# Splitting the last token pair's contribution to the MoE gather table into two column ranges, with a second PSUM bank, relocated scratch tiles and renumbered table semaphores

A Trainium2 kernel in raw Bass, reviewed for correctness before it was run.

## The reference

~~~python
import jax, jax.numpy as jnp
from jax import lax
import numpy as np
D_MODEL = 1024
BATCH = 1
SEQ = 512
DEPTH = 1
DEC_BATCH = 1
DEC_SEQ = 1024
PAST_LEN = 128
D_MIX = D_MODEL
A_WIDTH = D_MIX // 2
B_WIDTH = D_MIX - A_WIDTH
CHUNK = 128
A_HEADS = 4
A_HEAD_DIM = A_WIDTH // A_HEADS
POOL_WINDOWS = (2, 4, 8, 16)
B_GROUPS = len(POOL_WINDOWS)
B_GROUP_DIM = B_WIDTH // B_GROUPS
N_GROUPS = 4
EXPERTS_PER_GROUP = 8
N_EXPERTS = N_GROUPS * EXPERTS_PER_GROUP
TOP_K = 2
D_EXPERT = D_MODEL // 2
ROW_BLOCK = 128
N_MOD = 6
LN_EPS = 1e-5
ALPHA = (2.0 * DEPTH) ** 0.25
BETA = (8.0 * DEPTH) ** -0.25
kernel_name = "hybrid_sgu_pool_hmoe_encoder"
def layer_norm(x, g, b):
    xf = x.astype(jnp.float32)
    mu = jnp.mean(xf, axis=-1, keepdims=True)
    xc = xf - mu
    var = jnp.mean(xc * xc, axis=-1, keepdims=True)
    return (xc * lax.rsqrt(var + LN_EPS) * g + b).astype(x.dtype)
def multiscale_pool(p):
    bsz, s, _ = p.shape
    pg = p.reshape(bsz, s, B_GROUPS, B_GROUP_DIM).astype(jnp.float32)
    cs = jnp.concatenate([jnp.zeros((bsz, 1, B_GROUPS, B_GROUP_DIM), jnp.float32),
                          jnp.cumsum(pg, axis=1)], axis=1)
    t = jnp.arange(s)
    outs = []
    for g, w in enumerate(POOL_WINDOWS):
        lo = jnp.clip(t - w // 2, 0, s)
        hi = jnp.clip(t + w // 2, 0, s)
        win_sum = cs[:, hi, g] - cs[:, lo, g]
        cnt = (hi - lo).astype(jnp.float32)[None, :, None]
        outs.append(win_sum / cnt - pg[:, :, g])
    return jnp.stack(outs, axis=2).astype(p.dtype)
def token_mixer(h, w_in, v_norm_g, v_norm_b, w_spatial, b_spatial, w_pool, pool_scale, w_out):
    bsz, s, _ = h.shape
    z = h @ w_in
    za = jax.nn.gelu(z[..., :2 * A_WIDTH])
    u = za[..., :A_WIDTH]
    v = layer_norm(za[..., A_WIDTH:], v_norm_g, v_norm_b)
    v = v.reshape(bsz, s // CHUNK, CHUNK, A_HEADS, A_HEAD_DIM)
    v = jnp.einsum('hqp,bnphc->bnqhc', w_spatial, v) + b_spatial.T[:, :, None]
    a_out = u * v.reshape(bsz, s, A_WIDTH)
    pooled = multiscale_pool(z[..., 2 * A_WIDTH:])
    b_out = jnp.einsum('bsgc,gcd->bsgd', pooled, w_pool).reshape(bsz, s, B_WIDTH) * pool_scale
    return jnp.concatenate([a_out, b_out], axis=-1) @ w_out
def grouped_experts(h, e_id, e_w, w_gate_up, w_down):
    t_tok, d = h.shape
    tk = t_tok * TOP_K
    flat_e = e_id.reshape(-1)
    flat_w = e_w.reshape(-1)
    order = jnp.argsort(flat_e)
    sorted_e = flat_e[order]
    sorted_tok = (order // TOP_K).astype(jnp.int32)
    sorted_w = flat_w[order].astype(h.dtype)
    counts = jnp.bincount(flat_e, length=N_EXPERTS)
    padded = (counts + ROW_BLOCK - 1) // ROW_BLOCK * ROW_BLOCK
    seg_start = jnp.cumsum(counts) - counts
    pad_end = jnp.cumsum(padded)
    pad_start = pad_end - padded
    dest = pad_start[sorted_e] + jnp.arange(tk) - seg_start[sorted_e]
    n_blocks = -(-(tk + N_EXPERTS * (ROW_BLOCK - 1)) // ROW_BLOCK)
    rows = n_blocks * ROW_BLOCK
    buf_tok = jnp.full((rows,), t_tok, jnp.int32).at[dest].set(sorted_tok)
    buf_w = jnp.zeros((rows,), h.dtype).at[dest].set(sorted_w)
    block_e = jnp.minimum(jnp.searchsorted(pad_end, jnp.arange(n_blocks) * ROW_BLOCK, side='right'),
                          N_EXPERTS - 1)
    h_pad = jnp.concatenate([h, jnp.zeros((1, d), h.dtype)], axis=0)
    def block_fn(args):
        tok, w, e = args
        xb = h_pad[tok]
        gu = xb @ w_gate_up[e]
        y = (jax.nn.silu(gu[:, :D_EXPERT]) * gu[:, D_EXPERT:]) @ w_down[e]
        return y * w[:, None]
    yb = lax.map(block_fn, (buf_tok.reshape(n_blocks, ROW_BLOCK),
                            buf_w.reshape(n_blocks, ROW_BLOCK), block_e))
    out = jnp.zeros((t_tok + 1, d), h.dtype).at[buf_tok].add(yb.reshape(rows, d))
    return out[:t_tok]
def hierarchical_moe(h, w_route_group, b_route_group, w_route_expert, b_route_expert, w_gate_up, w_down):
    t_tok = h.shape[0]
    g_logits = (h @ w_route_group).astype(jnp.float32) + b_route_group
    g_prob = jax.nn.softmax(g_logits, axis=-1)
    g_idx = jnp.argmax(g_logits, axis=-1)
    g_w = jnp.take_along_axis(g_prob, g_idx[:, None], axis=-1)[:, 0]
    e_logits = (h @ w_route_expert).astype(jnp.float32).reshape(t_tok, N_GROUPS, EXPERTS_PER_GROUP) + b_route_expert
    e_logits = jnp.take_along_axis(e_logits, g_idx[:, None, None], axis=1)[:, 0]
    top_v, top_j = lax.top_k(e_logits, TOP_K)
    e_w = jax.nn.softmax(top_v, axis=-1) * g_w[:, None]
    e_id = g_idx[:, None].astype(jnp.int32) * EXPERTS_PER_GROUP + top_j.astype(jnp.int32)
    return grouped_experts(h, e_id, e_w, w_gate_up, w_down)
def encoder_layer(x, c, w_ada, b_ada, w_in, v_norm_g, v_norm_b, w_spatial, b_spatial, w_pool, pool_scale,
                  w_out, ln1_g, ln1_b, w_route_group, b_route_group, w_route_expert, b_route_expert,
                  w_gate_up, w_down, ln2_g, ln2_b):
    bsz, s, d = x.shape
    mod = (jax.nn.silu(c) @ w_ada + b_ada).reshape(bsz, 1, N_MOD, d)
    sh1, sc1, g1, sh2, sc2, g2 = (mod[:, :, i] for i in range(N_MOD))
    h = x * (1 + sc1) + sh1
    mix = token_mixer(h, w_in, v_norm_g, v_norm_b, w_spatial, b_spatial, w_pool, pool_scale, w_out)
    x = layer_norm(ALPHA * x + g1 * mix, ln1_g, ln1_b)
    h = x * (1 + sc2) + sh2
    y = hierarchical_moe(h.reshape(bsz * s, d), w_route_group, b_route_group, w_route_expert,
                         b_route_expert, w_gate_up, w_down).reshape(bsz, s, d)
    return layer_norm(ALPHA * x + g2 * y, ln2_g, ln2_b)
def trunk(x, c, w_ada, b_ada, w_in, v_norm_g, v_norm_b, w_spatial, b_spatial, w_pool, pool_scale,
          w_out, ln1_g, ln1_b, w_route_group, b_route_group, w_route_expert, b_route_expert,
          w_gate_up, w_down, ln2_g, ln2_b):
    for l in range(DEPTH):
        x = encoder_layer(x, c, w_ada[l], b_ada[l], w_in[l], v_norm_g[l], v_norm_b[l], w_spatial[l],
                          b_spatial[l], w_pool[l], pool_scale[l], w_out[l], ln1_g[l], ln1_b[l],
                          w_route_group[l], b_route_group[l], w_route_expert[l], b_route_expert[l],
                          w_gate_up[l], w_down[l], ln2_g[l], ln2_b[l])
    return x
def setup_inputs(seed: int = 0) -> dict:
    key = jax.random.key(seed)
    ks = jax.random.split(key, 26)
    L = DEPTH
    def nrm(k, shape, s):
        return jax.random.normal(k, shape, jnp.float32) * s
    return {
        "x_prompt": nrm(ks[0], (BATCH, SEQ, D_MODEL), 1.0),
        "x_sample": nrm(ks[1], (DEC_BATCH, DEC_SEQ, D_MODEL), 1.0),
        "c_prompt": nrm(ks[2], (BATCH, D_MODEL), 1.0),
        "c_sample": nrm(ks[3], (DEC_BATCH, D_MODEL), 1.0),
        "w_ada": nrm(ks[4], (L, D_MODEL, N_MOD * D_MODEL), D_MODEL ** -0.5),
        "b_ada": nrm(ks[5], (L, N_MOD * D_MODEL), 0.02),
        "w_in": nrm(ks[6], (L, D_MODEL, 2 * A_WIDTH + B_WIDTH), D_MODEL ** -0.5),
        "v_norm_g": 1.0 + nrm(ks[7], (L, A_WIDTH), 0.02),
        "v_norm_b": nrm(ks[8], (L, A_WIDTH), 0.02),
        "w_spatial": nrm(ks[9], (L, A_HEADS, CHUNK, CHUNK), CHUNK ** -0.5),
        "b_spatial": 1.0 + nrm(ks[10], (L, A_HEADS, CHUNK), 0.1),
        "w_pool": nrm(ks[11], (L, B_GROUPS, B_GROUP_DIM, B_GROUP_DIM), B_GROUP_DIM ** -0.5),
        "pool_scale": 1.0 + nrm(ks[12], (L, B_WIDTH), 0.1),
        "w_out": nrm(ks[13], (L, D_MIX, D_MODEL), BETA * D_MIX ** -0.5),
        "ln1_g": 1.0 + nrm(ks[14], (L, D_MODEL), 0.02),
        "ln1_b": nrm(ks[15], (L, D_MODEL), 0.02),
        "w_route_group": nrm(ks[16], (L, D_MODEL, N_GROUPS), D_MODEL ** -0.5),
        "b_route_group": nrm(ks[17], (L, N_GROUPS), 0.01),
        "w_route_expert": nrm(ks[18], (L, D_MODEL, N_EXPERTS), D_MODEL ** -0.5),
        "b_route_expert": nrm(ks[19], (L, N_GROUPS, EXPERTS_PER_GROUP), 0.01),
        "w_gate_up": nrm(ks[20], (L, N_EXPERTS, D_MODEL, 2 * D_EXPERT), D_MODEL ** -0.5),
        "w_down": nrm(ks[21], (L, N_EXPERTS, D_EXPERT, D_MODEL), BETA * D_EXPERT ** -0.5),
        "ln2_g": 1.0 + nrm(ks[22], (L, D_MODEL), 0.02),
        "ln2_b": nrm(ks[23], (L, D_MODEL), 0.02),
    }
def reference(x_prompt, x_sample, c_prompt, c_sample, w_ada, b_ada, w_in, v_norm_g, v_norm_b, w_spatial,
              b_spatial, w_pool, pool_scale, w_out, ln1_g, ln1_b, w_route_group, b_route_group,
              w_route_expert, b_route_expert, w_gate_up, w_down, ln2_g, ln2_b):
    y_prompt = trunk(x_prompt, c_prompt, w_ada, b_ada, w_in, v_norm_g, v_norm_b, w_spatial, b_spatial,
                     w_pool, pool_scale, w_out, ln1_g, ln1_b, w_route_group, b_route_group,
                     w_route_expert, b_route_expert, w_gate_up, w_down, ln2_g, ln2_b)
    y_sample = trunk(x_sample, c_sample, w_ada, b_ada, w_in, v_norm_g, v_norm_b, w_spatial, b_spatial,
                     w_pool, pool_scale, w_out, ln1_g, ln1_b, w_route_group, b_route_group,
                     w_route_expert, b_route_expert, w_gate_up, w_down, ln2_g, ln2_b)
    return (y_prompt, y_sample)
_drawn_inputs = setup_inputs
def setup_inputs(seed=0):
    import zlib
    import numpy as np
    out = dict(_drawn_inputs(seed))
    spreads = {}
    factors = {'v_norm_g': 5.944,
     'v_norm_b': 8.0,
     'b_route_group': 20.694,
     'b_route_expert': 13.566,
     'ln2_g': 7.961,
     'ln2_b': 8.214,
     'b_spatial': 3.036,
     'pool_scale': 2.76}
    for name, (base, spread) in spreads.items():
        noise = np.random.default_rng([zlib.crc32(name.encode()), seed]).standard_normal(out[name].shape)
        drawn = base * np.exp(spread * noise) if base else spread * noise
        out[name] = __import__('jax').numpy.asarray(drawn.astype(out[name].dtype))
    for name, factor in factors.items():
        out[name] = (out[name] * factor).astype(out[name].dtype)
    return out
~~~

## The kernel before

This version passed the check below.

Parts that the change does not touch are left out, as marked.

~~~python
from contextlib import ExitStack
import concourse.bass as bass
from concourse import mybir
F32 = mybir.dt.float32
F32R = mybir.dt.float32r
I32 = mybir.dt.int32
ACT = mybir.ActivationFunctionType
ALU = mybir.AluOpType
AX = mybir.AxisListType
P = 128
D = 1024
KD = D // P
SEQS = (512, 1024)
T = sum(SEQS)
NT = T // P
SEQ_TILES = ((0, SEQS[0] // P), (SEQS[0] // P, NT))
AW = D // 2
HEADS = 4
WINDOWS = (2, 4, 8, 16)
NG = 4
EPG = 8
NE = NG * EPG
DE = D // 2
KE = DE // P
NMOD = 6
EPS = 1e-5
ALPHA = 2.0 ** 0.25
PAIRS = 2 * T
MAXBLK = (PAIRS + NE * P) // P
TAB = MAXBLK + 2
EBLK = T // P
COLS = NE * EBLK
NO_ROW = 4096.0
FAR = 1e30
ROUND = float(3 * 2 ** 22 * P)
F_SLOTS = 4
F_BANKS = 4
GU_SLOTS = 7
DN_SLOTS = 4
ADA_N = 256
CB = 2 * KD
NCOL = CB + HEADS + len(WINDOWS)
PT = 2 * P
NP = T // PT
FIRST_PAIRS, LAST_PAIRS = (0, 2), (1, 5)
EDGE = 8
HALO = 16
PW = HALO + PT + EDGE
ADA0_SLOTS = 3
WIN_SLOTS = 3
N_OPEN = 2
POINTS = ((0, "k6"), (0, "k7"),
# ... lines 53 to 55 left out
POINT_BANK = {"k6": 6, "k7": 7, "u1": 2, "u3": 3, "p1": 4, "p3": 5}
POINT_ORDER = ("k6", "k7", "u1", "u3", "p1", "p3")
N_LATE = len(POINTS)
Z_AT = (1, 0, 2, 3, 4, 5)
PE_TILES = (NT - 4, NT - 3, NT - 2)
N_AHEAD = 3
N_DIAG = 8
# ... lines 63 to 80 left out
def encoder(nc, ins, outs):
    ctx = ExitStack()
    with ctx:
        names = []
        def sem(name):
            names.append(name)
            return ctx.enter_context(nc.semaphore(name))
# ... lines 88 to 100 left out
        KB = 1024
# ... lines 102 to 214 left out
        iota_c = r.take("iota_c", [P, P])
        iota_b = r.take("iota_b", [P, COLS])
        iota_p = r.take("iota_p", [P, 1])
        tiles128 = r.take("tiles128", [P, EBLK])
        rev = r.take("rev", [P, NE])
        first_row = r.take("first_row", [P, NE])
        vals = r.take("vals", [P, 2, NT])
        both = r.take("both", [P, 2, NE])
        earlier = r.take("earlier", [P, 2, NE])
# ... lines 224 to 232 left out
        slot_r = r.take("slot_r", [P, 2, 2])
        blk_f = r.take("blk_f", [P, 2, 2])
        in_f = r.take("in_f", [P, 2, 2])
        assert r.at <= Z0 + 16 * KB
        r = Region(Z0)
        pick_v = r.take("pick_v", [P, 2, 2, COLS], F32R)
        pick_in = r.take("pick_in", [P, 2, 2, P], F32R)
        assert r.at <= Z0 + 8 * KB
        r = Region(C1)
# ... lines 242 to 256 left out
        act_s = r.take("act_s", [P, DE])
        aT_h = r.take("aT_h", [P, KE, P], F32R)
        aT_l = r.take("aT_l", [P, KE, P], F32R)
        WT0 = r.at
        x0_at = C0 + 17792
        r = Region(x0_at)
        x0T_h = r.take("x0T_h", [P, KD, P], F32R)
        x0T_l = r.take("x0T_l", [P, KD, P], F32R)
        xg0 = r.take("xg0", [P, D])
        assert x0_at >= C1 + 4 * KD * P * 4 and x0_at >= C0 + DN_SLOTS // 2 * 2 * D * 4 and r.at <= C0 + DN_SLOTS * 2 * D * 4
        r = Region(WT0 + 2 * KB)
        y_sb = r.take("y_sb", [P, D])
        g_idx = r.take("g_idx", [P, 1], I32)
        s_idx = r.take("s_idx", [P, 1], I32)
        g_idx0 = r.take("g_idx0", [P, 1], I32)
        table_g = r.take("table_g", [P, COLS], I32)
        table_s = r.take("table_s", [P, COLS], I32)
        assert r.at <= TOP0
        tab_u = Region(r.at - COLS * 4).take("tab_u", [P, COLS])
        r = Region(WT0)
        g_a = r.take("g_a", [P, NT, NG])
        gmax = r.take("gmax", [P, NT])
        gw = r.take("gw", [P, NT])
        ex = r.take("ex", [P, NT])
        den = r.take("den", [P, NT])
        tab_neg = r.take("tab_neg", [P, COLS])
        spare = r.take("spare", [1, 1])
        assert r.at <= WT0 + 2 * KB
        iota_r = Region(r.at - 32 - COLS * 4).take("iota_r", [P, P])
        r = Region(C0)
        diag = r.take("diag", [P, 2, NT, P])
# ... lines 288 to 330 left out
        ps = [ctx.enter_context(nc.psum_tensor(f"bank{b}", [P, 512], F32)) for b in range(8)]
        mod_d = nc.dram_tensor("mod_rows", (2, NMOD * D), F32).ap()
        h2_d = nc.dram_tensor("h2_rows", (1 + T, D), F32).ap()
        x1_d = nc.dram_tensor("x1_rows", (T, D), F32).ap()
        y_d = nc.dram_tensor("y_rows", (PAIRS, D), F32).ap()
# ... lines 336 to 346 left out
        S = {n: sem(n) for n in (
# ... lines 348 to 356 left out
            " res_ready var_ready rstd_ready shift_ready x1_ready x1_stored h2_ready h2_stored h2T_made h2T_copied"
            " logit_made logit_read lT_made lT_copied"
            " rt_consts sel_ready ranked rank_read pick_ready picked tab_ready eid_ready list_pe list_dve w_act"
            " idx_ready gathered0 gathered xgT_made xT_h_made xT_l_made gu_split_h gu_split_l dn_split_h"
# ... lines 361 to 388 left out
        def _(sp):
# ... lines 390 to 578 left out
            for t in range(NT):
                s = t % F_SLOTS
                if t >= F_SLOTS:
                    sp.wait_ge(S["y_summed"], 2 * (t - F_SLOTS + 1))
                for part in ((slice(0, 512), slice(512, D)) if t == 0 else (slice(0, D),)):
                    sp.dma_start(y0[s][:, part], y_d[bass.ds(t * P, P), part]).then_inc(y_loaded[s] if part.start == 0 else S["y_half"], 16)
                    sp.dma_start(y1[s][:, part], y_d[bass.ds(T + t * P, P), part]).then_inc(y_loaded[s] if part.start == 0 else S["y_half"], 16)
# ... lines 586 to 589 left out
        def _(pool):
# ... lines 591 to 614 left out
            def routing_consts():
# ... lines 616 to 620 left out
                nc.gpsimd.affine_select(out=tri[:], in_=tri[:], compare_op=ALU.is_gt, fill=0.0, base=0,
                                        pattern=[[1, P]], channel_multiplier=-1).then_inc(S["rt_consts"], 1)
                for dst, pattern, at, step in ((iota_c[:], [[-1, P]], 0, 0), (iota_b[:], [[P, COLS]], 0, 0), (iota_p[:], [[0, 1]], 0, 1), (tiles128[:], [[P, EBLK]], 0, 0),
                                               (rev[:], [[-1, NE]], NE, 0), (first_row[:], [[T, NE]], 0, 0),
                                               (vals[:, 0, :], [[P, NT]], 1, 1), (vals[:, 1, :], [[-P, NT]], -1, -1)):
                    nc.gpsimd.iota(dst, pattern=pattern, base=at, channel_multiplier=step,
                                   allow_small_or_imprecise_dtypes=True).then_inc(S["rt_consts"], 1)
# ... lines 628 to 642 left out
            for t in range(NT):
                rstd_of(t)
            pool.wait_ge(S["tab_ready"], 1)
            pool.wait_ge(S["h2_stored"], 16 * NT)
            pool.wait_ge(S["x1_ready"], NT)
            def column(i):
                return pool.value_load(block_c[0:1, bass.ds(i, 1)], min_val=0, max_val=COLS - 1)
            def gather_first():
                nc.gpsimd.tensor_copy(g_idx0[:], table_g[:, 0:1]).then_inc(S["idx_ready"], 1)
                pool.wait_ge(S["idx_ready"], 1)
                nc.gpsimd.indirect_dma_start(out=xg0[:], out_offset=None, in_=h2_d,
                                             in_offset=bass.IndirectOffsetOnAxis(ap=g_idx0[:, 0:1], axis=0)).then_inc(S["gathered0"], 16)
            def gather(i):
                if not (isinstance(i, int) and i == 1):
                    pool.wait_ge(S["gathered"], 16 * (i - 1))
                    pool.wait_ge(S["xgT_made"], i)
                nc.gpsimd.tensor_copy(g_idx[:], table_g[:, bass.ds(column(i), 1)]).then_inc(S["idx_ready"], 1)
                pool.wait_ge(S["idx_ready"], i + 1)
                pool.sem_inc(S["pool_carrier"], 1)
                nc.gpsimd.indirect_dma_start(out=xg[:], out_offset=None, in_=h2_d,
                                             in_offset=bass.IndirectOffsetOnAxis(ap=g_idx[:, 0:1], axis=0)).then_inc(S["gathered"], 16)
            def clear_last():
                pool.wait_ge(S["tab_ready"], 2)
                st.done(nc.gpsimd.tensor_copy(s_idx[:], table_s[:, bass.ds(column(last_block), 1)]))
                st.sync()
                nc.gpsimd.indirect_dma_start(out=y_d, out_offset=bass.IndirectOffsetOnAxis(ap=s_idx[:, 0:1], axis=0),
                                             in_=y_sb[:], in_offset=None, bounds_check=PAIRS - 1,
                                             oob_is_err=False).then_inc(S["y_scattered"], 16)
                nc.gpsimd.iota(iota_r[:], pattern=[[1, P]], base=0, channel_multiplier=0,
                               allow_small_or_imprecise_dtypes=True).then_inc(S["rt_consts"], 1)
            def scatter(i):
                pool.wait_ge(S["y_scattered"], 16 * i + 16)
                nc.gpsimd.tensor_copy(s_idx[:], table_s[:, bass.ds(column(i), 1)]).then_inc(S["y_idx"], 1)
                pool.wait_ge(S["y_idx"], i + 1)
                pool.wait_ge(S["y_ready"], i + 2)
                pool.sem_inc(S["pool_carrier"], 1)
                nc.gpsimd.indirect_dma_start(out=y_d, out_offset=bass.IndirectOffsetOnAxis(ap=s_idx[:, 0:1], axis=0),
                                             in_=y_sb[:], in_offset=None, bounds_check=PAIRS - 1,
                                             oob_is_err=False).then_inc(S["y_scattered"], 16)
            gather_first()
            pool.wait_ge(S["eid_ready"], 1)
            gather(1)
            n_blocks = pool.value_load(block_n[0:1, 0:1], min_val=NE, max_val=MAXBLK)
            last_block = pool.value_load(block_n[0:1, 1:2], min_val=NE - 1, max_val=MAXBLK - 1)
            pool.wait_ge(S["g2_row"], 2)
            nc.gpsimd.dma_start(mod_d[:, 5 * D:], g2_rows[:], accum_op=ALU.add).then_inc(S["g2_added"], 16)
            st.done(pool.memset(y_sb[:], 0.0))
            gather(2)
            clear_last()
            gather(3)
            scatter(0)
            with pool.Fori(2, last_block) as i:
                gather(i + 2)
                scatter(i - 1)
            scatter(last_block - 1)
            pool.wait_ge(S["gathered"], 16 * n_blocks)
            pool.sem_inc(S["pool_carrier"], 1)
            for t in range(NT):
                if t < NT - 1:
                    pool.wait_ge(S["f_stats"], 2 * t + 2)
# ... lines 703 to 708 left out
        def _(act):
# ... lines 710 to 718 left out
            def high_h(t):
                half = slice(t % 2 * P, (t % 2 + 1) * P)
                act.wait_ge(S["h_ready"], t - 1)
                nc.scalar.activation(hT_h[t // 2 % 2][:, :, half], h_raw[t // 2 % 2][:, :, half], ACT.Copy).then_inc(S["hT_h_made"], 1)
# ... lines 723 to 727 left out
            def high_win(k):
                act.wait_ge(win_loaded[k % WIN_SLOTS], 16 * (k // WIN_SLOTS + 1))
                for part in ((slice(0, AW), slice(AW, 3 * AW)) if k == 0 else (slice(0, 3 * AW),)):
                    nc.scalar.activation(win_h[:, k, part], win_raw[k % WIN_SLOTS][:, part], ACT.Copy).then_inc(S["win_h_made"], 1)
            def k_high(k):
# ... lines 733 to 868 left out
            def high_aT(i):
                act.wait_ge(S["aT_e_made"], i + 1)
                nc.scalar.activation(aT_h[:], ps[4][:].rearrange("p (k m) -> p k m", k=KE), ACT.Copy).then_inc(S["aT_h_made"], 1)
            def high_x0T():
                act.wait_ge(S["xgT_made"], 1)
# ... lines 874 to 936 left out
                        high_dn(0, c)
                else:
                    with act.If(expert_of(i - 1) < e):
                        for c in range(2):
                            high_dn(e, c)
                    take_y(i - 1)
                high_aT(i)
            expert_block(0, first=True)
            expert_block(1)
            with act.Fori(2, last_block) as i:
                expert_block(i)
            expert_last()
            act.wait_ge(S["tab_ready"], 3)
            def make_diag(first, end):
                for t in range(first, end):
                    for c in range(2):
                        last = nc.scalar.activation(diag[:, c, t, :], ident[:], ACT.Copy, scale=wts[:, c, t:t + 1])
                last.then_inc(S["w_act"], 1)
            make_diag(0, N_DIAG)
            act.wait_ge(S["list_dve"], 8)
            act.wait_ge(S["dn_used"], 2 * last_block + 2)
            for b in range(2):
                nc.scalar.activation(last_h[:, 512 * b:512 * (b + 1)], ps[2 + b][:], ACT.Copy, scale=last_w[:, 0:1]).then_inc(S["w_act"], 1)
            act.wait_ge(S["last_loaded"], 64)
            nc.scalar.activation(bias_h[:], ln2_b[0:1, :], ACT.Copy).then_inc(S["w_act"], 1)
# ... lines 962 to 991 left out
        def _(dve):
# ... lines 993 to 1012 left out
            def low_win(k):
                dve.wait_ge(S["win_h_made"], k + 2)
                part = slice(AW if k == 0 else 0, 3 * AW)
                nv.tensor_tensor(win_l[:, k, part], win_raw[k % WIN_SLOTS][:, part], win_h[:, k, part].bitcast(F32), ALU.subtract).then_inc(S["win_l_made"], 1)
            def low_win_u():
# ... lines 1018 to 1210 left out
            def logits_out(t):
                dve.wait_ge(S["logit_made"], t + 1)
                nv.tensor_tensor(logits[:, t, :], ps[5][:, 0:NG + NE] if t == NT - 1 else ps[6][:, 2 * P:2 * P + NG + NE], router_b[:], ALU.add).then_inc(S["logit_read"], 1)
            def first_max(dst, tmp, mx, src, n, how=ALU.is_equal):
                for a in range(2):
                    st.done(nv.scalar_tensor_tensor(tmp[:, a, :], src[:, a, :], mx[:, a:a + 1], rev[:, 0:n], ALU.is_ge, ALU.mult))
                st.sync()
                step(nv.tensor_reduce(em[:], tmp, AX.X, ALU.max))
                step(nv.tensor_tensor(dst, tmp, em[:, :, None].to_broadcast([P, 2, n]), how))
            def select(j):
                a, b = 2 * j, 2 * j + 2
                G, E = logits[:, a:b, 0:NG], logits[:, a:b, NG:NG + NE]
                dve.wait_ge(S["logit_read"], b)
                if j >= 1:
                    dve.wait_ge(S["ranked"], j)
                    st.done(nv.tensor_tensor(earlier[:, 0, :], earlier[:, 1, :], both[:, 1, :], ALU.add))
                step(nv.tensor_reduce(gm[:], G, AX.X, ALU.max))
                first_max(g_b[:], g_b[:], gm, G, NG, ALU.not_equal)
                step(nv.scalar_tensor_tensor(e2[:].rearrange("p t (g e) -> p t g e", g=NG), g_b[:, :, :, None].to_broadcast([P, 2, NG, EPG]), -FAR,
                                             E.rearrange("p t (g e) -> p t g e", g=NG), ALU.mult, ALU.add))
                step(nv.tensor_reduce(v12[:, 0, a:b], e2[:], AX.X, ALU.max))
                first_max(oh[:, 0], e_t[:], v12[:, 0, a:b], e2[:], NE)
                step(nv.scalar_tensor_tensor(e2[:], oh[:, 0], -2 * FAR, e2[:], ALU.mult, ALU.add))
                step(nv.tensor_reduce(v12[:, 1, a:b], e2[:], AX.X, ALU.max))
                first_max(oh[:, 1], e_t[:], v12[:, 1, a:b], e2[:], NE)
                nv.tensor_tensor(both[:], oh[:, 0], oh[:, 1], ALU.add).then_inc(S["sel_ready"], 1)
# ... lines 1237 to 1239 left out
            def places(j):
                dve.wait_ge(S["ranked"], j + 1)
                nv.tensor_tensor(pos[:], ps[4][:, 0:2 * NE].rearrange("p (t e) -> p t e", t=2),
                                 first_row[:, None, :].to_broadcast([P, 2, NE]), ALU.add).then_inc(S["rank_read"], 1)
                dve.wait_ge(S["rank_read"], j + 1)
                step(nv.tensor_tensor(prod[:], oh[:], pos[:, None, :, :].to_broadcast([P, 2, 2, NE]), ALU.mult))
                step(nv.tensor_reduce(slot_f[:], prod[:], AX.X, ALU.add))
                step(nv.tensor_scalar(slot_r[:], slot_f[:], 0.5 - P // 2, ROUND, ALU.add, ALU.add))
                st.done(nv.tensor_scalar(blk_f[:], slot_r[:], ROUND, None, ALU.subtract))
                step(nv.scalar_tensor_tensor(in_f[:], slot_r[:], ROUND, slot_f[:], ALU.subtract, ALU.subtract))
            def picks(j):
                if j >= 1:
                    dve.wait_ge(S["picked"], j)
                nv.tensor_tensor(pick_in[:], iota_c[:, None, None, :].to_broadcast([P, 2, 2, P]),
                                 in_f[:, :, :, None].to_broadcast([P, 2, 2, P]), ALU.is_equal).then_inc(S["pick_ready"], 1)
                for c in range(2):
                    for t in range(2):
                        nv.tensor_scalar(pick_v[:, c, t, :], iota_b[:], blk_f[:, c, t:t + 1], vals[:, c, 2 * j + t:2 * j + t + 1],
                                         ALU.is_equal, ALU.mult).then_inc(S["pick_ready"], 1)
            dve.wait_ge(S["a_ready"], NP)
            for t in range(NT):
                q = 0 if t < SEQ_TILES[0][1] else 1
                second(t, q)
                if t == 2:
                    logits_out(0)
                if t < NT - 2:
                    low_z(t + 2, t % 2, t // 2 + 1)
                else:
                    if t == NT - 1:
                        places(4)
# ... lines 1270 to 1284 left out
                    else:
                        places((t - 3) // 2)
                        picks((t - 3) // 2)
            logits_out(NT - 1)
            select(5)
            nv.tensor_tensor(total[:], earlier[:, 1, :], both[:, 1, :], ALU.add).then_inc(S["list_dve"], 1)
            places(5)
            picks(5)
            dve.wait_ge(S["list_pe"], 1)
            step(nv.tensor_tensor(full[:], ps[5][0:NE, 0:EBLK], tiles128[0:NE, :], ALU.is_gt))
            step(nv.tensor_reduce(nblk[:], full[:], AX.X, ALU.add))
            nv.tensor_scalar(nblk_w[:], nblk[:].to_broadcast([NE, TAB]), 1.0, None, ALU.max).then_inc(S["list_dve"], 1)
            dve.wait_ge(S["picked"], 6)
            step(nv.tensor_scalar(tab_neg[:], ps[7][:, 0:COLS], -1.0, None, ALU.mult))
            nv.tensor_tensor(table_g[:], ps[7][:, 0:COLS], tab_neg[:], ALU.max).then_inc(S["tab_ready"], 1)
            dve.wait_ge(S["list_pe"], 2)
            end = ps[5][0:TAB, 1:NE + 1]
            step(nv.tensor_scalar(ended[:], end, iota_p[0:TAB, 0:1], None, ALU.is_le))
            st.done(nv.tensor_reduce(le_n[:], ended[:], AX.X, ALU.add))
            step(nv.tensor_tensor(ended_at[:], ended[:], end, ALU.mult))
            st.done(nv.tensor_reduce(le_at[:], ended_at[:], AX.X, ALU.max))
            st.done(nv.tensor_copy(block_n[:, 0:1], ps[5][0:1, NE:NE + 1]))
            st.done(nv.tensor_copy(block_n[:, 2:3], ps[5][0:1, NE - 1:NE]))
            st.done(nv.tensor_scalar(block_n[:, 1:2], ps[5][0:1, NE:NE + 1], -1.0, None, ALU.add))
            step(nv.tensor_scalar(e_col[:, 0:1], le_n[:], float(NE - 1), None, ALU.min))
            step(nv.tensor_tensor(since[:], iota_p[0:TAB, :], le_at[:], ALU.subtract))
            step(nv.scalar_tensor_tensor(e_col[:, 1:2], e_col[:, 0:1], float(EBLK), since[:], ALU.mult, ALU.add))
            nv.tensor_scalar(e_col[:, 1:2], e_col[:, 1:2], float(COLS - 1), None, ALU.min).then_inc(S["list_dve"], 1)
            step(nv.tensor_reduce(gmax[:], logits[:, :, 0:NG], AX.X, ALU.max))
            st.done(nv.tensor_tensor(g_a[:], logits[:, :, 0:NG], gmax[:, :, None].to_broadcast([P, NT, NG]), ALU.subtract))
            st.sync()
# ... lines 1316 to 1319 left out
            st.sync()
            def low_gu(e, c):
                dve.wait_ge(S["gu_split_h"], 4 * e + c + 1)
                nv.tensor_tensor(gu_slot(gu_l, e, c), gu_slot(gu_raw, e, c), gu_slot(gu_h, e, c).bitcast(F32), ALU.subtract).then_inc(S["gu_split_l"], 1)
# ... lines 1324 to 1331 left out
            def low_aT(i):
                dve.wait_ge(S["aT_h_made"], i + 1)
                nv.tensor_tensor(aT_l[:], ps[4][:].rearrange("p (k m) -> p k m", k=KE), aT_h[:].bitcast(F32), ALU.subtract).then_inc(S["aT_l_made"], 1)
            def low_x0T():
                dve.wait_ge(S["x1_ready"], NT)
                for b in range(2):
                    dve.wait_ge(S["xT_h_made"], b + 1)
                    nv.tensor_tensor(x0T_l[:, 4 * b:4 * b + 4, :], ps[2 + b][:].rearrange("p (k m) -> p k m", k=4),
                                     x0T_h[:, 4 * b:4 * b + 4, :].bitcast(F32), ALU.subtract).then_inc(S["xT_l_made"], 1)
            def low_xT(i):
                dve.wait_ge(S["xT_h_made"], i + 2)
                bank = 0 if isinstance(i, int) and i == 1 else 2
                for b in range(2):
                    last = nv.tensor_tensor(xT_l[:, 4 * b:4 * b + 4, :], ps[bank + b][:].rearrange("p (k m) -> p k m", k=4),
                                            xT_h[:, 4 * b:4 * b + 4, :].bitcast(F32), ALU.subtract)
                last.then_inc(S["xT_l_made"], 1)
            n_blocks = dve.value_load(block_n[0:1, 0:1], min_val=NE, max_val=MAXBLK)
            def expert_of(i):
                return dve.value_load(block_e[0:1, bass.ds(i, 1)], min_val=0, max_val=NE - 1)
            for c in range(2):
                low_gu(0, c)
            low_x0T()
            for c in range(2, 4):
                low_gu(0, c)
            def scatter_table():
                v = ps[7][:, 0:COLS]
                st.done(nv.tensor_tensor(tab_neg[:], v, tab_neg[:], ALU.max))
                step(nv.tensor_scalar(tab_u[:], v, 0.0, float(T), ALU.is_lt, ALU.mult))
                step(nv.tensor_tensor(tab_neg[:], tab_neg[:], tab_u[:], ALU.add))
                step(nv.tensor_scalar(tab_u[:], v, 0.0, NO_ROW, ALU.is_equal, ALU.mult))
                nv.scalar_tensor_tensor(table_s[:], tab_neg[:], -1.0, tab_u[:], ALU.add, ALU.add).then_inc(S["tab_ready"], 1)
            def weights():
                dve.wait_ge(S["w_act"], 1)
                st.done(nv.tensor_reduce(gw[:], g_a[:], AX.X, ALU.add))
                step(nv.tensor_scalar(den[:], ex[:], 1.0, None, ALU.add))
                step(nv.tensor_tensor(den[:], den[:], gw[:], ALU.mult))
                step(nv.reciprocal(wts[:, 0, :], den[:]))
                nv.tensor_tensor(wts[:, 1, :], wts[:, 0, :], ex[:], ALU.mult).then_inc(S["tab_ready"], 1)
            def expert_block(i, first=False, second=False):
                e, e_next = expert_of(i), expert_of(i + 1)
                with dve.If(e < e_next):
                    for c in range(1 if first else 2 if second else 3):
                        low_gu(e_next, c)
                if first:
                    low_xT(1)
                    with dve.If(e < e_next):
                        for c in (1, 2):
                            low_gu(e_next, c)
                gate(i)
                if first:
# ... lines 1382 to 1384 left out
                if second:
                    with dve.If(e < e_next):
                        low_gu(e_next, 2)
                with dve.If(e < e_next):
                    low_gu(e_next, 3)
                if first:
                    low_dn(0, 0)
# ... lines 1392 to 1409 left out
            gate(last_block)
            last_col = dve.value_load(block_c[0:1, bass.ds(last_block, 1)], min_val=0, max_val=COLS - 1)
            last_s = table_s[:, bass.ds(last_col, 1)]
            dve.wait_ge(S["xT_l_made"], n_blocks + 1)
# ... lines 1414 to 1432 left out
            for b in range(2):
                c = slice(512 * b, 512 * (b + 1))
                dve.wait_ge(S["w_act"], 3 + b)
                nv.scalar_tensor_tensor(last_l[:, c], ps[2 + b][:], last_w[:, 0:1], last_h[:, c].bitcast(F32), ALU.mult, ALU.subtract).then_inc(S["list_dve"], 1)
# ... lines 1437 to 1470 left out
        def _(pe):
            mm = nc.tensor.matmul
            def warm(bank, n):
                for _ in range(n):
                    mm(ps[bank][:, 0:P], ident[:], ident[:], start=True, stop=True)
# ... lines 1476 to 1682 left out
            def route(t):
                pe.wait_ge(S["h2T_copied"], t + 1)
                if 1 <= t < NT - 1:
                    pe.wait_ge(S["logit_read"], t)
                for k in range(KD):
                    last = mm(ps[5][:, 0:NG + NE] if t == NT - 1 else ps[6][:, 2 * P:2 * P + NG + NE], h2T[:, k, :], router_w[:, k, :], start=k == 0, stop=k == KD - 1)
                last.then_inc(S["logit_made"], 1)
            def route_parts(t):
                pe.wait_ge(S["h2T_copied"], t + 1)
                pe.wait_ge(S["logit_read"], t)
                for k in range(KD):
                    g = k % 2 * P // 2
# ... lines 1695 to 1697 left out
                pe.wait_ge(S["lT_copied"], t - 1)
                mm(ps[6][:, 2 * P:2 * P + NG + NE], lT[0:P // 2 + NG + NE, :], fold[0:P // 2 + NG + NE, :], start=True, stop=True).then_inc(S["logit_made"], 1)
            def rank(j):
                out = ps[4][:, 0:2 * NE]
                pe.wait_ge(S["h2T_copied"], min(2 * j + 3, NT))
                pe.wait_ge(S["sel_ready"], 2 * j + 2)
                mm(out, tri[:], both[:].rearrange("p t e -> p (t e)"), start=True, stop=False)
                mm(out, ones[:], earlier[:].rearrange("p t e -> p (t e)"), start=False, stop=True).then_inc(S["ranked"], 1)
            def pick(j):
                for c in range(2):
                    for t in range(2):
                        pe.wait_ge(S["pick_ready"], 5 * j + 2 * c + t + 2)
                        last = mm(ps[7][:, 0:COLS], pick_in[:, c, t, :], pick_v[:, c, t, :], start=j + c + t == 0, stop=j == 5 and c + t == 2)
                last.then_inc(S["picked"], 1)
            def g2_part(n0, n1):
                pe.wait_ge(S["g2_loaded"], 32)
                pe.wait_ge(S["res_ready"], NT - 1)
                for n in range(n0, n1):
                    b, k = n // KD, n % KD
                    last = mm(ps[b][0:2, :], c_cols[:, k, :], g2_raw[b][:, k, :], start=k == 0, stop=k == KD - 1)
                if n1 == 2 * KD:
                    last.then_inc(S["g2_made"], 1)
            pe.wait_ge(S["u_gelu"], 2 * NP)
            for b in range(2):
                mix_half(0, b, first=True)
# ... lines 1723 to 1729 left out
            for t in range(2, NT):
# ... lines 1731 to 1739 left out
                if t >= 5 and t % 2 == 1:
                    pick((t - 5) // 2)
                mix_half(t, 1)
                if t == 2:
# ... lines 1744 to 1747 left out
            rank(4)
            route(NT - 2)
            g2_part(1, 4)
            h2_transposes(NT - 1)
            g2_part(4, 5)
            route(NT - 1)
            pick(4)
            g2_part(5, 8)
            rank(5)
            pe.wait_ge(S["list_dve"], 1)
            mm(ps[5][0:NE, 0:EBLK], total[:], ones[:, 0:EBLK], start=True, stop=True).then_inc(S["list_pe"], 1)
            g2_part(8, 10)
            pick(5)
            pe.wait_ge(S["list_dve"], 2)
            mm(ps[5][0:TAB, 0:NE + 1], nblk_w[:], tri[0:NE, 0:NE + 1], start=True, stop=True).then_inc(S["list_pe"], 1)
            g2_part(10, 13)
            pe.wait_ge(S["list_dve"], 3)
            for v in range(2):
                last = mm(ps[5][0:1, v * TAB:(v + 1) * TAB], e_col[:, v:v + 1], ident[0:TAB, 0:TAB], start=True, stop=True)
            last.then_inc(S["list_pe"], 1)
            g2_part(13, 16)
            def x_transposes(i):
                x, bank = xg, 2
                if isinstance(i, int) and i == 0:
                    x = xg0
                    pe.wait_ge(S["gathered0"], 16)
                else:
                    pe.wait_ge(S["gathered"], 16 * i)
                if isinstance(i, int) and i == 1:
                    bank = 0
                    pe.wait_ge(S["g2_row"], 2)
                elif isinstance(i, int) and i == 2:
                    pe.wait_ge(S["xT_l_made"], 2)
# ... lines 1781 to 1785 left out
            def gate_up_first():
                for c in range(4):
# ... lines 1788 to 1791 left out
                    for b in range(2):
                        n = slice(512 * b, 512 * (b + 1))
                        for k in range(2):
                            kk = 2 * c + k
# ... lines 1796 to 1799 left out
            def gate_up(i, e, chunks=range(4)):
# ... lines 1801 to 1804 left out
                for c in chunks:
                    pe.wait_ge(S["gu_split_l"], 4 * e + c + 1)
                    w_h, w_l = gu_slot(gu_h, e, c), gu_slot(gu_l, e, c)
                    for b in range(2):
                        n = slice(512 * b, 512 * (b + 1))
                        for k in range(2):
                            kk = 2 * c + k
                            last = three(ps[b][:], xT_h[:, kk, :], xT_l[:, kk, :], w_h[:, k, n], w_l[:, k, n], kk == 0, kk == KD - 1)
                    last.then_inc(S["gu_used"], 1)
            def a_transposes_e(i):
                pe.wait_ge(S["act_ready"], i + 1)
                if not (isinstance(i, int) and i == 0):
                    pe.wait_ge(S["aT_l_made"], i)
                for k in range(KE):
                    last = nc.tensor.transpose(ps[4][:, k * P:(k + 1) * P], act_s[:, k * P:(k + 1) * P], ident[:])
                last.then_inc(S["aT_e_made"], 1)
            def down(i, e, halves=range(2)):
                pe.wait_ge(S["aT_l_made"], i + 1)
                pe.wait_ge(S["y_ready"], i + 1)
                for c in halves:
                    pe.wait_ge(S["dn_split_l"], 2 * e + c + 1)
                    w_h, w_l = dn_slot(dn_h, e, c), dn_slot(dn_l, e, c)
                    for b in range(2):
                        n = slice(512 * b, 512 * (b + 1))
                        for k in range(2):
                            kk = 2 * c + k
                            last = three(ps[5 + b][:], aT_h[:, kk, :], aT_l[:, kk, :], w_h[:, k, n], w_l[:, k, n], kk == 0, kk == KE - 1)
                    last.then_inc(S["dn_used"], 1)
            def down_last():
# ... lines 1834 to 1836 left out
                for b in range(2):
                    n = slice(512 * b, 512 * (b + 1))
                    for k in range(2):
                        mm(ps[2 + b][:], aT_h[:, k, :], w_h[:, k, n], start=k == 0, stop=False)
                        mm(ps[2 + b][:], aT_h[:, k, :], w_l[:, k, n], start=False, stop=False)
                pe.wait_ge(S["aT_l_made"], last_block + 1)
                for b in range(2):
                    n = slice(512 * b, 512 * (b + 1))
                    for k in range(2):
                        last = mm(ps[2 + b][:], aT_l[:, k, :], w_h[:, k, n], start=False, stop=False)
                last.then_inc(S["dn_used"], 1)
            def expert_of(i):
                return pe.value_load(block_e[0:1, bass.ds(i, 1)], min_val=0, max_val=NE - 1)
            x_transposes(0)
            warm(6, 10)
            pe.wait_ge(S["eid_ready"], 1)
            n_blocks = pe.value_load(block_n[0:1, 0:1], min_val=NE, max_val=MAXBLK)
            last_block = pe.value_load(block_n[0:1, 1:2], min_val=NE - 1, max_val=MAXBLK - 1)
            gate_up_first()
            e_second = expert_of(1)
            gate_up(1, e_second, range(2))
            a_transposes_e(0)
            gate_up(1, e_second, range(2, 4))
            x_transposes(2)
            down(0, 0)
            a_transposes_e(1)
            with pe.Fori(2, last_block) as i:
# ... lines 1864 to 1880 left out
            for b in range(2):
                n = slice(512 * b, 512 * (b + 1))
                for k in range(2):
                    last = three(ps[2 + b][:], aT_h[:, 2 + k, :], aT_l[:, 2 + k, :], w_h[:, k, n], w_l[:, k, n], False, k == 1)
# ... lines 1885 to 1902 left out
            for t in range(NT):
# ... lines 1904 to 1909 left out
                for b in range(2):
                    n = slice(512 * b, 512 * (b + 1))
                    if t + b == 1 and b == 1:
                        pe.wait_ge(S["y_half"], 32)
# ... lines 1914 to 1919 left out
            for i, t in enumerate(PE_TILES):
                pe.wait_ge(S["list_dve"], 11)
                pe.wait_ge(S["f_gated"], t + 1)
                for b in range(2):
                    n, out = slice(512 * b, 512 * (b + 1)), ps[2 * (t % F_BANKS) + b][:]
                    mm(out, ones_row[:], bias_h[:, n], start=True, stop=False)
                    mm(out, ones_row[:], bias_l[:, n], start=False, stop=False)
                pe.wait_ge(S["f_diag"], i + 1)
                pe.wait_ge(S["f_gained"], t + 1)
                for b in range(2):
                    n, out = slice(512 * b, 512 * (b + 1)), ps[2 * (t % F_BANKS) + b][:]
                    mm(out, diag_r[:, i, :], fin[t][:, n], start=False, stop=True).then_inc(S["f_summed"], 1)
INPUTS = ["x_prompt", "x_sample", "c_prompt", "c_sample", "w_ada", "b_ada", "w_in", "v_norm_g", "v_norm_b",
          "w_spatial", "b_spatial", "w_pool", "pool_scale", "w_out", "ln1_g", "ln1_b", "w_route_group",
          "b_route_group", "w_route_expert", "b_route_expert", "w_gate_up", "w_down", "ln2_g", "ln2_b"]
OUTPUTS = [(1, 512, D), (1, 1024, D)]
def kernel(**inputs):
# ... lines 1937 to 1941 left out
    for name in INPUTS:
        a = np.ascontiguousarray(inputs[name])
        arrays[f"in_{name}"] = a
        ins[name] = nc.dram_tensor(f"in_{name}", a.shape, mybir.dt.from_np(a.dtype), kind="ExternalInput").ap()
    outs = [nc.dram_tensor(f"out_{i}", shape, F32, kind="ExternalOutput").ap() for i, shape in enumerate(OUTPUTS)]
# ... lines 1947 to 1950 left out
~~~

## The change

The first expert blocks need only the columns of experts 0 and 1, so the last pair's one-hot picks are built and multiplied for those 24 columns first. That publishes the start of `table_g` earlier. The other 360 columns are produced after the block list, in the shadow of the first gather. The last pair accumulates in bank 6 and is added to bank 7, and `tab_ready` gains one step for the second part.

~~~diff
--- before.py
+++ after.py
@@ -28,8 +28,9 @@
 PAIRS = 2 * T
 MAXBLK = (PAIRS + NE * P) // P
 TAB = MAXBLK + 2
 EBLK = T // P
+FIRST = 2 * (T // P)
 COLS = NE * EBLK
 NO_ROW = 4096.0
 FAR = 1e30
 ROUND = float(3 * 2 ** 22 * P)
@@ -271,9 +272,10 @@
         g_idx0 = r.take("g_idx0", [P, 1], I32)
         table_g = r.take("table_g", [P, COLS], I32)
         table_s = r.take("table_s", [P, COLS], I32)
         assert r.at <= TOP0
-        tab_u = Region(r.at - COLS * 4).take("tab_u", [P, COLS])
+        tab_v = Region(r.at - COLS * 4).take("tab_v", [P, COLS])
+        tab_u = Region(WT0 - KE * P * 4).take("tab_u", [P, COLS])
         r = Region(WT0)
         g_a = r.take("g_a", [P, NT, NG])
         gmax = r.take("gmax", [P, NT])
         gw = r.take("gw", [P, NT])
@@ -661,9 +663,9 @@
                 pool.sem_inc(S["pool_carrier"], 1)
                 nc.gpsimd.indirect_dma_start(out=xg[:], out_offset=None, in_=h2_d,
                                              in_offset=bass.IndirectOffsetOnAxis(ap=g_idx[:, 0:1], axis=0)).then_inc(S["gathered"], 16)
             def clear_last():
-                pool.wait_ge(S["tab_ready"], 2)
+                pool.wait_ge(S["tab_ready"], 3)
                 st.done(nc.gpsimd.tensor_copy(s_idx[:], table_s[:, bass.ds(column(last_block), 1)]))
                 st.sync()
                 nc.gpsimd.indirect_dma_start(out=y_d, out_offset=bass.IndirectOffsetOnAxis(ap=s_idx[:, 0:1], axis=0),
                                              in_=y_sb[:], in_offset=None, bounds_check=PAIRS - 1,
@@ -686,8 +688,9 @@
             last_block = pool.value_load(block_n[0:1, 1:2], min_val=NE - 1, max_val=MAXBLK - 1)
             pool.wait_ge(S["g2_row"], 2)
             nc.gpsimd.dma_start(mod_d[:, 5 * D:], g2_rows[:], accum_op=ALU.add).then_inc(S["g2_added"], 16)
             st.done(pool.memset(y_sb[:], 0.0))
+            pool.wait_ge(S["tab_ready"], 2)
             gather(2)
             clear_last()
             gather(3)
             scatter(0)
@@ -945,9 +948,9 @@
             expert_block(1)
             with act.Fori(2, last_block) as i:
                 expert_block(i)
             expert_last()
-            act.wait_ge(S["tab_ready"], 3)
+            act.wait_ge(S["tab_ready"], 4)
             def make_diag(first, end):
                 for t in range(first, end):
                     for c in range(2):
                         last = nc.scalar.activation(diag[:, c, t, :], ident[:], ACT.Copy, scale=wts[:, c, t:t + 1])
@@ -1251,11 +1254,13 @@
                 if j >= 1:
                     dve.wait_ge(S["picked"], j)
                 nv.tensor_tensor(pick_in[:], iota_c[:, None, None, :].to_broadcast([P, 2, 2, P]),
                                  in_f[:, :, :, None].to_broadcast([P, 2, 2, P]), ALU.is_equal).then_inc(S["pick_ready"], 1)
+                pick_cols(j, slice(0, FIRST if j == 5 else COLS))
+            def pick_cols(j, n):
                 for c in range(2):
                     for t in range(2):
-                        nv.tensor_scalar(pick_v[:, c, t, :], iota_b[:], blk_f[:, c, t:t + 1], vals[:, c, 2 * j + t:2 * j + t + 1],
+                        nv.tensor_scalar(pick_v[:, c, t, n], iota_b[:, n], blk_f[:, c, t:t + 1], vals[:, c, 2 * j + t:2 * j + t + 1],
                                          ALU.is_equal, ALU.mult).then_inc(S["pick_ready"], 1)
             dve.wait_ge(S["a_ready"], NP)
             for t in range(NT):
                 q = 0 if t < SEQ_TILES[0][1] else 1
@@ -1293,11 +1298,15 @@
             dve.wait_ge(S["list_pe"], 1)
             step(nv.tensor_tensor(full[:], ps[5][0:NE, 0:EBLK], tiles128[0:NE, :], ALU.is_gt))
             step(nv.tensor_reduce(nblk[:], full[:], AX.X, ALU.add))
             nv.tensor_scalar(nblk_w[:], nblk[:].to_broadcast([NE, TAB]), 1.0, None, ALU.max).then_inc(S["list_dve"], 1)
+            def gather_table(n):
+                step(nv.tensor_copy(tab_neg[:, n], ps[7][:, n]))
+                step(nv.tensor_tensor(tab_v[:, n], ps[6][:, n], tab_neg[:, n], ALU.add))
+                step(nv.tensor_scalar(tab_neg[:, n], tab_v[:, n], -1.0, None, ALU.mult))
+                nv.tensor_tensor(table_g[:, n], tab_v[:, n], tab_neg[:, n], ALU.max).then_inc(S["tab_ready"], 1)
             dve.wait_ge(S["picked"], 6)
-            step(nv.tensor_scalar(tab_neg[:], ps[7][:, 0:COLS], -1.0, None, ALU.mult))
-            nv.tensor_tensor(table_g[:], ps[7][:, 0:COLS], tab_neg[:], ALU.max).then_inc(S["tab_ready"], 1)
+            gather_table(slice(0, FIRST))
             dve.wait_ge(S["list_pe"], 2)
             end = ps[5][0:TAB, 1:NE + 1]
             step(nv.tensor_scalar(ended[:], end, iota_p[0:TAB, 0:1], None, ALU.is_le))
             st.done(nv.tensor_reduce(le_n[:], ended[:], AX.X, ALU.add))
@@ -1347,20 +1356,23 @@
                 last.then_inc(S["xT_l_made"], 1)
             n_blocks = dve.value_load(block_n[0:1, 0:1], min_val=NE, max_val=MAXBLK)
             def expert_of(i):
                 return dve.value_load(block_e[0:1, bass.ds(i, 1)], min_val=0, max_val=NE - 1)
-            for c in range(2):
-                low_gu(0, c)
+            pick_cols(5, slice(FIRST, COLS))
+            low_gu(0, 0)
+            dve.wait_ge(S["picked"], 7)
+            gather_table(slice(FIRST, COLS))
             low_x0T()
-            for c in range(2, 4):
+            for c in range(1, 4):
                 low_gu(0, c)
             def scatter_table():
-                v = ps[7][:, 0:COLS]
+                v = tab_v[:]
                 st.done(nv.tensor_tensor(tab_neg[:], v, tab_neg[:], ALU.max))
                 step(nv.tensor_scalar(tab_u[:], v, 0.0, float(T), ALU.is_lt, ALU.mult))
                 step(nv.tensor_tensor(tab_neg[:], tab_neg[:], tab_u[:], ALU.add))
                 step(nv.tensor_scalar(tab_u[:], v, 0.0, NO_ROW, ALU.is_equal, ALU.mult))
                 nv.scalar_tensor_tensor(table_s[:], tab_neg[:], -1.0, tab_u[:], ALU.add, ALU.add).then_inc(S["tab_ready"], 1)
+                dve.wait_ge(S["tab_ready"], 3)
             def weights():
                 dve.wait_ge(S["w_act"], 1)
                 st.done(nv.tensor_reduce(gw[:], g_a[:], AX.X, ALU.add))
                 step(nv.tensor_scalar(den[:], ex[:], 1.0, None, ALU.add))
@@ -1706,9 +1718,15 @@
             def pick(j):
                 for c in range(2):
                     for t in range(2):
                         pe.wait_ge(S["pick_ready"], 5 * j + 2 * c + t + 2)
-                        last = mm(ps[7][:, 0:COLS], pick_in[:, c, t, :], pick_v[:, c, t, :], start=j + c + t == 0, stop=j == 5 and c + t == 2)
+                        last = mm(ps[7][:, 0:COLS], pick_in[:, c, t, :], pick_v[:, c, t, :], start=j + c + t == 0, stop=j == 4 and c + t == 2)
+                last.then_inc(S["picked"], 1)
+            def pick_last(n, ready):
+                for c in range(2):
+                    for t in range(2):
+                        pe.wait_ge(S["pick_ready"], ready + 2 * c + t + 1)
+                        last = mm(ps[6][:, n], pick_in[:, c, t, :], pick_v[:, c, t, n], start=c + t == 0, stop=c + t == 2)
                 last.then_inc(S["picked"], 1)
             def g2_part(n0, n1):
                 pe.wait_ge(S["g2_loaded"], 32)
                 pe.wait_ge(S["res_ready"], NT - 1)
@@ -1756,16 +1774,19 @@
             rank(5)
             pe.wait_ge(S["list_dve"], 1)
             mm(ps[5][0:NE, 0:EBLK], total[:], ones[:, 0:EBLK], start=True, stop=True).then_inc(S["list_pe"], 1)
             g2_part(8, 10)
-            pick(5)
+            pe.wait_ge(S["logit_read"], NT - 1)
+            pick_last(slice(0, FIRST), 26)
             pe.wait_ge(S["list_dve"], 2)
             mm(ps[5][0:TAB, 0:NE + 1], nblk_w[:], tri[0:NE, 0:NE + 1], start=True, stop=True).then_inc(S["list_pe"], 1)
             g2_part(10, 13)
             pe.wait_ge(S["list_dve"], 3)
             for v in range(2):
                 last = mm(ps[5][0:1, v * TAB:(v + 1) * TAB], e_col[:, v:v + 1], ident[0:TAB, 0:TAB], start=True, stop=True)
             last.then_inc(S["list_pe"], 1)
+            pe.wait_ge(S["tab_ready"], 1)
+            pick_last(slice(FIRST, COLS), 30)
             g2_part(13, 16)
             def x_transposes(i):
                 x, bank = xg, 2
                 if isinstance(i, int) and i == 0:
@@ -1847,9 +1868,9 @@
                 last.then_inc(S["dn_used"], 1)
             def expert_of(i):
                 return pe.value_load(block_e[0:1, bass.ds(i, 1)], min_val=0, max_val=NE - 1)
             x_transposes(0)
-            warm(6, 10)
+            warm(4, 10)
             pe.wait_ge(S["eid_ready"], 1)
             n_blocks = pe.value_load(block_n[0:1, 0:1], min_val=NE, max_val=MAXBLK)
             last_block = pe.value_load(block_n[0:1, 1:2], min_val=NE - 1, max_val=MAXBLK - 1)
             gate_up_first()
~~~

## The check

The check is the build for the chip, then a run in the instruction-level simulator with its race detector on. The run must end, and the outputs must be finite and agree with the reference within bounds. The ways it can end:

A. it passes
B. a data race: two accesses to the same memory (SBUF, PSUM or DRAM) that nothing orders, a PSUM bank conflict among them
C. a semaphore race: a wait that different increments can meet, or an increment or clear that is not ordered with a wait and can change what the wait sees
D. deadlock or hang: instructions wait on each other for ever, whether the build finds the cycle, the simulator stops, or the run times out
E. NaN or inf turns up in an output or on the way
F. wrong values: finite, but they differ from the reference by more than the check allows
G. a read of memory that was never written or still holds another tile's data, or an access out of bounds
H. the build refuses the kernel: no space, an operand or instruction that the hardware rules do not allow, or a check of the builder such as low-precision accumulation
I. the chip stops the program with an error

## The review, before the run

**Column split.** `EBLK` is 12, `COLS` is 384 and `FIRST` is 24. `nblk_w` is at least 1, so block 0 is column 0, and block 1 is column 1 or 12. Both are below 24, so `gather_first` and `gather(1)` may run at `tab_ready` 1. `gather(2)` and later follow `pool.wait_ge(S["tab_ready"], 2)`. The dynamic read in `gather(1)` is bounded only by `COLS - 1`, but its actual address stays below 24, clear of the second write.

**Semaphore counts.**
- `pick_ready`: pairs 0–4 give 25, the last `pick_in` gives 26, the short columns 27–30 and the long ones 31–34. `pick_last(..., 26)` and `pick_last(..., 30)` wait for exactly these.
- `picked`: five from `pick`, then 6 and 7. DVE waits for 6 and 7.
- `tab_ready`: two `gather_table` calls, `scatter_table`, `weights`, all on DVE. Pool's 3 and ACT's 4 match.

**Bank 6.** Its last logits are tile 10, since tile 11 uses bank 5. `pe.wait_ge(S["logit_read"], NT - 1)` waits for 11 reads, which covers tile 10. The second group's `start` waits for `tab_ready` 1, so DVE has finished reading columns 0–23. That `start` clears bits, not data. DVE's second read ends in a `step` before `low_x0T`. `down(0)` rewrites bank 6 only after `aT_l_made`, later on DVE.

**Bank 7.** `pick(4)` now closes the group with `j == 4`. All 384 columns are written, and PE does not return to the bank before DVE reads it.

**Bank 4.** `warm(4, 10)` follows rank 5. `places(5)` read that bank before `picks(5)`, and PE has since waited for those picks. The next writer is PE itself.

**Scratch.** `tab_v` shares bytes with `table_s`. `scatter_table` finishes reading `v` through `step` before its last instruction writes `table_s`. `tab_u` now lies in the first 1536 bytes of the 2048-byte `aT_l`. The new `dve.wait_ge(S["tab_ready"], 3)` closes its last read before a later `low_aT`. This needs `scatter_table` to run before `low_aT(0)`; its call is not shown, but the wait makes sense only in that order. `iota_r` shares bytes with `tab_neg`, and Pool writes it after `tab_ready` 3.

**Numerics and operand rules.** Each slot receives at most one nonzero value, so bank 6 plus bank 7 is exact. The Trainium skill's PSUM page says a VectorE instruction may take at most one tensor input from PSUM. The `tensor_copy` of bank 7 into `tab_neg` respects that. Both column ranges are written before they are read.

**Deadlock.** PE's second `pick_last` needs `tab_ready` 1 and DVE's long picks. Those come before DVE's waits on `low_gu(0, 0)` and on `picked` 7. `list_pe` 3 is incremented before PE blocks. A cycle would need DVE to wait, directly or through another engine, for a signal that PE sends in or after its second `pick_last`, such as `g2_made`, in the few omitted lines before the picks. Those lines end in `st.sync()`, which suggests list or weight work instead. Chunks of `low_gu(0, c)` keep their order.

**Least trusted place.** The second `pick_cols` call extends the life of `pick_v` and `pick_in` (Z0 to Z0+8 KB) and of `iota_b`, `vals` and `blk_f` (below Z0+16 KB). Before, the picks were dead at `picked` 6 and the constants at `list_dve` 3. Now they live until `picked` 7. If an omitted weight load into that space is released by `list_dve` or `eid_ready`, it races with the second picks. No such release is visible and no load line was changed. A release that follows the first expert's `xT_l_made` or `gu_used` would still be ordered. The earlier first write to the bytes of `table_s` is a smaller concern of the same kind; the adjacent `table_g` was already written at that moment.

Every visible dependency closes, and the neighbouring hazards (bank 6 warm-up, `tab_u`, Pool's wait) were all moved consistently.

A 56%, B 27%, C 2%, D 5%, E 1%, F 3%, G 3%, H 2%, I 1%.

Forecast: A

## The result

The version passed the check.

## An earlier try

An earlier version of this change failed with a data race:

~~~text
PsumBankConflict: PSUM bank conflict (core 0): DVE READ(bank6) and the earlier PE WRITE(bank6) both use PSUM bank 6, partitions 0-31, and nothing orders them: the earlier instruction is PE instruction #3156 and engine DVE is only synchronized with PE instructions through #3141. Two engines may not access one 2048-byte PSUM bank within the same 32-partition quadrant at the same time, reads included and whether or not their bytes overlap (here partitions 0-127 on PE and 0-127 on DVE): the bank is one single-ported RAM per partition and the hardware does not arbitrate. On trn2 the NEFF runs to completion and NRT reports TRAINIUM_NC_ERROR_TYPE_PSUM_COLLISION (NRT_EXEC_COMPLETED_WITH_ERR, code 1004), a colliding read can return corrupted data and a colliding Activation or DVE write is mostly dropped; measured for every pairing of a PE write, an Activation read or write and a DVE read or write in one block, clean across quadrants and across banks. Order the two with a semaphore wait, or put them on different banks. (neuron-cc's scheduler fences such pairs, in a pass concourse does not run; Tile serializes the accesses to each PSUM bank.)
[cut]
~~~

From that version to this one:

~~~diff
--- before.py
+++ after.py
@@ -1365,18 +1365,19 @@
             for c in range(1, 4):
                 low_gu(0, c)
             def scatter_table():
                 v = tab_v[:]
                 st.done(nv.tensor_tensor(tab_neg[:], v, tab_neg[:], ALU.max))
                 step(nv.tensor_scalar(tab_u[:], v, 0.0, float(T), ALU.is_lt, ALU.mult))
                 step(nv.tensor_tensor(tab_neg[:], tab_neg[:], tab_u[:], ALU.add))
                 step(nv.tensor_scalar(tab_u[:], v, 0.0, NO_ROW, ALU.is_equal, ALU.mult))
                 nv.scalar_tensor_tensor(table_s[:], tab_neg[:], -1.0, tab_u[:], ALU.add, ALU.add).then_inc(S["tab_ready"], 1)
+                dve.wait_ge(S["tab_ready"], 3)
             def weights():
                 dve.wait_ge(S["w_act"], 1)
                 st.done(nv.tensor_reduce(gw[:], g_a[:], AX.X, ALU.add))
                 step(nv.tensor_scalar(den[:], ex[:], 1.0, None, ALU.add))
                 step(nv.tensor_tensor(den[:], den[:], gw[:], ALU.mult))
                 step(nv.reciprocal(wts[:, 0, :], den[:]))
                 nv.tensor_tensor(wts[:, 1, :], wts[:, 0, :], ex[:], ALU.mult).then_inc(S["tab_ready"], 1)
             def expert_block(i, first=False, second=False):
                 e, e_next = expert_of(i), expert_of(i + 1)
@@ -1862,19 +1863,19 @@
                 pe.wait_ge(S["aT_l_made"], last_block + 1)
                 for b in range(2):
                     n = slice(512 * b, 512 * (b + 1))
                     for k in range(2):
                         last = mm(ps[2 + b][:], aT_l[:, k, :], w_h[:, k, n], start=False, stop=False)
                 last.then_inc(S["dn_used"], 1)
             def expert_of(i):
                 return pe.value_load(block_e[0:1, bass.ds(i, 1)], min_val=0, max_val=NE - 1)
             x_transposes(0)
-            warm(6, 10)
+            warm(4, 10)
             pe.wait_ge(S["eid_ready"], 1)
             n_blocks = pe.value_load(block_n[0:1, 0:1], min_val=NE, max_val=MAXBLK)
             last_block = pe.value_load(block_n[0:1, 1:2], min_val=NE - 1, max_val=MAXBLK - 1)
             gate_up_first()
             e_second = expert_of(1)
             gate_up(1, e_second, range(2))
             a_transposes_e(0)
             gate_up(1, e_second, range(2, 4))
             x_transposes(2)
~~~

## Which parts matter

Each of these was run through the same check:

- the change without its part at lines 665 to 690 (from `pool.wait_ge(S["tab_ready"], 2)`) of the kernel before: read memory that it had not written, or went out of bounds ("RuntimeError: Attempt to read data for sbuf tensor table_s_186 (id: 143) accessed memory that's potentially conflicting with /   - tab_v_187 (line 98, ")
- the change without its part at lines 1297 to 1357 (from `dve.wait_ge(S["picked"], 6)`) of the kernel before: deadlocked ("DeadlockException: Deadlock detected! / simulate(): machine quiescent with 17 timeline(s) still parked — deadlock: /   core 0 I-1078: parked on SemWait { wait: SyncWait { sync_type: semaphore, id: 143, ant_name: Some("g2_row"), wait_mode: sem_ge_imm, wait_value: Some(2), wait_reg: None }, receive_overhead_ns: 8 }")

## Why

**Bank 6 was the real hazard.** DVE now reads bank 6 late, in the second `gather_table`: `nv.tensor_tensor(tab_v[:, n], ps[6][:, n], tab_neg[:, n], ALU.add)`. DVE starts it after `dve.wait_ge(S["picked"], 7)`, which orders it behind the second `pick_last`. It does not hold back what PE does next.

In the earlier try PE went on with `g2_part(13, 16)` (bank 1), `x_transposes(0)` (banks 2 and 3) and then `warm(6, 10)`. The tool reported "DVE READ(bank6) and the earlier PE WRITE(bank6)", with PE instruction #3156 past the last synchronised #3141. Of the printed PE code in that stretch, only the warm-up writes bank 6, so it is the writer. The warm-up result is never used, but the write still conflicts.

`warm(4, 10)` removes it. DVE's last visible read of bank 4 before that is in `places(5)`, ahead of the picks that PE has already waited for. The next visible write there is PE's own `a_transposes_e(0)`. The next visible write to bank 6 is `down(0, 0)`, behind `pe.wait_ge(S["aT_l_made"], i + 1)`.

**Both `pick_last` groups start safely.** The first waits for `logit_read` 11. The second waits for `tab_ready` 1, after DVE has read columns 0 to 23. Both waits may be redundant. `select(5)` waits for `logit_read` 12 before the last picks, and the long picks follow the first `gather_table` on DVE. Removing either was not run.

**The counts close.** `pick_ready` ends at 34: 25 from five pairs, 26 for `pick_in`, 27–30 short, 31–34 long. The run without the DVE part shows the dependency. PE still waits for 31 at `pick_last(slice(FIRST, COLS), 30)`, while DVE stops at 30. That line stands before `g2_part(13, 16)`, whose last matmul increments `g2_made`, so PE never reaches it.

The tool showed a waiter on `g2_row` 2. Pool's `pool.wait_ge(S["g2_row"], 2)` is a printed candidate. PE's own wait on `g2_row` comes later in its code. The step from `g2_made` to `g2_row` is in omitted lines.

**`tab_ready` renumbering.** It is now 1 and 2 for the gather table, 3 for `table_s`, 4 for the weights. `tab_v` occupies the bytes of `table_s`. With Pool's part left out, `clear_last` went at 2, when those bytes still held `tab_v`, and the tool refused the read of `table_s`. Waiting for 3 also keeps Pool's `iota_r` off `tab_neg` until the last read of it. That run removed the added wait before `gather(2)` as well, so it does not show whether that wait is needed alone.

**Scratch reuse.** `scatter_table` finishes reading `v` in a `step` before its last instruction writes `table_s`. `tab_u` lies inside `aT_l` (1536 of 2048 bytes). The added `dve.wait_ge(S["tab_ready"], 3)` completes the last read of `tab_u` before DVE goes on to later writes of `aT_l`. Whether the detector demands this wait was not run; the earlier try failed on bank 6 first.

**Values.** Each table slot gets at most one nonzero contribution, so adding the two banks is exact. Copying bank 7 to `tab_neg` first leaves one PSUM input per VectorE instruction.

## On a chip

The race detector checks what this routing of this input executes; `column(i)` and `last_block` come from the data, so other routings and their timing are open. By the Trainium skill's page "PSUM — Partial Sum Buffer", a bank collision on the chip ends the run with status 1004 and mostly wrong reads, and near the edge of the overlap reads can be wrong without the error; nothing shown is a run of this kernel on a chip.

## The review in hindsight

The forecast was right. The steps that decided it are the bank-by-bank trace and the `tab_ready` count, "Pool's 3 and ACT's 4 match". The runs bear on both, though ACT's 4 was not reverted alone: reverting Pool's part produced the refused read of `table_s`, and the earlier try failed on bank 6.

One weakness is real. The review checked `warm(4, 10)` only for bank 4 being free. It never spelled out that the old `warm(6, 10)` would have been unordered against the second `gather_table` read, and it names the bank 6 warm-up only in the closing summary. That was the hazard most worth numbers.

The place it trusted least, the longer life of `pick_v`, `iota_b` and `vals`, gave no error in the run. Doubt there was fair, since the loads into that space are not printed. Its deadlock check identified `g2_made` as the signal to watch. The run without the DVE part stopped with a waiter on `g2_row`, consistent with PE being held before `g2_part(13, 16)`.

## What to carry to other kernels

When a read of a PSUM bank moves later or to another bank, list every later access to that bank by any other engine, reads and warm-up matmuls with discarded results included. A semaphore from the producing matmul orders the read after that matmul, not before the producer's next write. When a producer gains a step on a counting semaphore, recheck the count of every waiter, above all where two tensors share bytes and the old count now marks the wrong owner.
